# A change to a kernel

A Trainium2 kernel in raw Bass. Each change is traced through the code before it is run; then its result is given, and at the end why.

## The inputs

From the reference program:

~~~python
D_MODEL = 1024
BATCH = 1
SEQ = 256
DEPTH = 2
N_MIXERS = 4
EPS = 1e-6
F32 = jnp.float32
OUT_SCALE = 0.5
A_HEADS = 4
A_DQK = 128
A_DV = 256
A_CHUNK = 64
A_IN = 2 * A_HEADS * A_DQK + 2 * A_HEADS * A_DV + 2 * A_HEADS
B_HEADS = 8
B_DH = 128
B_BLOCK = 256
B_TOPK = 3
B_QBLOCK = 128
ROPE_THETA = 500000.0
ROPE_DIMS = B_DH // 4
B_IN = 3 * B_HEADS * B_DH
C_HEADS = 4
C_DK = D_MODEL // C_HEADS
C_DV = 2 * C_DK
C_CHUNK = 128
C_ROPE_THETA = 10000.0
C_IN = 2 * C_HEADS * C_DK + 2 * C_HEADS * C_DV
D_RNN = D_MODEL
D_BLOCKS = 4
D_BW = D_RNN // D_BLOCKS
D_CONV = 4
LRU_C = 8.0
D_FF = ((8 * D_MODEL // 3 + 255) // 256) * 256
N_LAYERS_A = len(range(0, DEPTH, N_MIXERS))
N_LAYERS_B = len(range(1, DEPTH, N_MIXERS))
N_LAYERS_C = len(range(2, DEPTH, N_MIXERS))
N_LAYERS_D = len(range(3, DEPTH, N_MIXERS))
DEPTH_2 = 1
HEAD_DIM = 64
ROPE_THETA_2 = 10000.0
RMS_EPS = 1e-6
NEG_INF = -1e30
BLOCK = 128
A_Q_HEADS = 8
A_KV_HEADS = 2
A_GROUP = A_Q_HEADS // A_KV_HEADS
def setup_inputs(seed=0):
    out = dict(first_inputs(seed))
    for name, value in second_inputs(seed + 1).items():
        if name != "x":
            out[name + "_2"] = value
    return out
def setup_inputs(seed=0):
    import zlib
    import numpy as np
    out = dict(_drawn_inputs(seed))
    spreads = {}
    factors = {'norm_mix': 3.448,
     'norm_ffn': 3.502,
     'a_g_out': 7.305,
     'b_g_q': 8.0,
     'b_g_k': 8.0,
     'sink_a_2': 8.0,
     'qn_a_2': 21.551,
     'kn_a_2': 8.0,
     'conv_b_2': 25.464,
     'filt_f1_2': 14.333,
     'qn_c_2': 3.26,
     'kn_c_2': 3.014,
     'lam_q1_2': 22.335,
     'lam_q2_2': 17.674,
     'subln_c_2': 20.346,
     'filt_b2_2': 2.686,
     'filt_f2_2': 8.0,
     'hy_d_2': 4.791,
     'lam_k2_2': 3.092,
     'norm2_g_2': 8.0}
    for name, (base, spread) in spreads.items():
        noise = np.random.default_rng([zlib.crc32(name.encode()), seed]).standard_normal(out[name].shape)
        drawn = base * np.exp(spread * noise) if base else spread * noise
        out[name] = jnp.asarray(drawn.astype(out[name].dtype))
    for name, factor in factors.items():
        out[name] = (out[name] * factor).astype(out[name].dtype)
    return out
~~~

## The kernel

This version passes the check below. Parts that the changes do not touch are left out, as marked.

~~~python
from contextlib import ExitStack
import math
import numpy as np
import concourse.bass as bass
from concourse import mybir
F32 = mybir.dt.float32
F32R = mybir.dt.float32r
I32 = mybir.dt.int32
ALU = mybir.AluOpType
ACT = mybir.ActivationFunctionType
AXX = mybir.AxisListType.X
P = 128
S = 256
NT = S // P
DM = 1024
# ... lines 16 to 21 stand in the diff
FB = DFF // 256
AH, ADK, ADV = 4, 128, 256
BH, BD, BROT = 8, 128, 32
HW = 512
WQ, CH = 8, 4
HD = 64
# ... lines 28 to 36 left out
U_A = 0
U_AO = U_A + 4 * N_IN_A
U_F0 = U_AO + KT
FFN_UNITS = 4 + 6 * (FB - 1) + 2
U_B = U_F0 + FFN_UNITS
U_BO = U_B + 4 * N_IN_B
U_F1 = U_BO + KT
U_C = U_F1 + FFN_UNITS
# ... lines 45 to 55 left out
IN_BLOCKS = ([(U_A + 4 * i, 512, 2 * (i % 2)) for i in range(6)]
# ... lines 57 to 62 left out
ACT_BLOCKS = {4, 5} | set(range(12, 26))
ACT_EVACS = [sum(2 if j in ACT_BLOCKS else 1 for j in range(i + 1)) for i in range(len(IN_BLOCKS))]
# ... lines 65 to 70 left out
B_SCORE = (4, 5, 4, 5, 0, 0, 0, 0)
# ... lines 72 to 79 left out
CONSTS = {}
# ... lines 81 to 84 left out
    CONSTS[_name] = (_at, _n)
    _at += _n
N_CONST = _at
# ... lines 88 to 129 left out
def decay_table():
    pos = np.arange(S, dtype=np.float32)
    t = (pos / np.float32(S - 1)).astype(np.float32)
    lo, hi = math.log(1e-2) / 1.5, math.log(1e-2) / 0.3
    deltas = np.abs(np.linspace(lo, hi, HW, dtype=np.float32))
# ... lines 135 to 140 left out
for _name, _n in (("bg", 8), ("gq", BD), ("gk", BD), ("qa", HD), ("ka", HD), ("qc", HD), ("kc", HD),
# ... lines 142 to 147 left out
def build(nc, D, out):
    with ExitStack() as ctx:
        def sb(name, shape, dt=F32):
            return ctx.enter_context(nc.sbuf_tensor(name, shape, dt))
        sems = {}
        def sem(name):
            if name not in sems:
# ... lines 155 to 163 stand in the diff
        brh = sb("brh", [P, 4, S], F32R)
        brl = sb("brl", [P, 4, S], F32R)
        hid = sb("hid", [P, NT, 256])
        sil = sb("sil", [P, NT, 256])
        con = sb("con", [P, N_CONST])
# ... lines 169 to 177 stand in the diff
        rq_a = sb("rq_a", [P, 64])
        rq_t = sb("rq_t", [P, 64])
        sm = sb("sm", [P, 512])
        work_at = -(-nc.sbuf_base // 32) * 32
        work = sb("work", [P, N_WORK])
        obh = nc.alloc_sbuf_tensor_at("obh", [P, 4, S], F32R, offset=work_at + 4 * 4608)
        obl = nc.alloc_sbuf_tensor_at("obl", [P, 4, S], F32R, offset=work_at + 4 * (W_H + 1024))
        ps = [ctx.enter_context(nc.psum_tensor(f"ps{i}", [P, 512], F32)) for i in range(8)]
        def C(name):
            o, n = CONSTS[name]
            return con[:, o:o + n]
        def R(name):
            o, n = PRM[name]
            return prm[:, o:o + n]
        def W(o, n):
            return work[:, o:o + n]
        ident = C("ident")
# ... lines 195 to 201 left out
        A_qk = W(0, 2048).rearrange("p (t n) -> p t n", t=NT)
# ... lines 203 to 218 left out
        fw1 = work[0:33, 12824:12824 + 64]
# ... lines 220 to 225 left out
        glog = sm[:, 368:384].rearrange("p (t c) -> p t c", t=NT)
# ... lines 227 to 267 left out
        def tap(name, n):
            c = TAPS[name] + n
            return gcol[:, c:c + 1]
        raw_loaded = [sem(f"raw_loaded{i}") for i in range(RING)]
        hi_ready, lo_ready, unit_used = sem("hi_ready"), sem("lo_ready"), sem("unit_used")
        turned, turned_hi, turned_lo = sem("turned"), sem("turned_hi"), sem("turned_lo")
        x_ready, ssq_ready, rstd_ready = sem("x_ready"), sem("ssq_ready"), sem("rstd_ready")
        half_used = sem("half_used")
# ... lines 276 to 285 stand in the diff
            xv = D["x"][0].rearrange("(t p) n -> p t n", p=P)
            for t in range(NT):
                nc.sync.dma_start(x[:, t, :], xv[:, t, :]).then_inc(sem(f"x_loaded{t}"), 16)
            def load(u, halves):
                if u >= RING:
                    sp.wait_ge(unit_used, u - RING + 1)
                for dst, src in halves:
# ... lines 293 to 301 stand in the diff
                    load(u0 + k, [(v[:, nb, :], w[k * P:(k + 1) * P, nb * 512:(nb + 1) * 512])
                                  for nb in range(2)])
            def load_ffn(u0, gate_w, gate_n0, up_w, up_n0, down_w):
                gv = gate_w.rearrange("(k p) n -> p k n", p=P)
# ... lines 306 to 312 stand in the diff
                    load(u0 + i, up((u0 + i) % RING, i, 0))
                with sp.Fori(1, FB) as j:
                    for c in range(6):
                        slot = (u0 + 4 + c) % RING
                        sp.wait_ge(unit_used, 6 * j + (u0 - 2 + c - RING + 1))
                        if c < 4:
                            pairs = up(slot, c, j * 256)
                        else:
                            v = unit_view(raw, slot, 512)
                            src = dv[:, bass.ds(2 * j + (c - 6), 1), :]
                            pairs = [(v[:, nb:nb + 1, :], src[:, :, nb * 512:(nb + 1) * 512]) for nb in range(2)]
                        for dst, s in pairs:
                            nc.sync.dma_start(dst, s).then_inc(raw_loaded[slot], 16)
                for k in range(2):
                    u = u0 + 4 + 6 * (FB - 1) + k
                    v = unit_view(raw, u % RING, 512)
                    load(u, [(v[:, nb, :], down_w[(2 * FB - 2 + k) * P:(2 * FB - 1 + k) * P, nb * 512:(nb + 1) * 512])
                             for nb in range(2)])
            load_in(U_A, D["a_w_in"][0], 0)
            sp.wait_ge(sem("cleared"), 2)
            rows = [("ffn", D["norm_ffn"].rearrange("l (k p) -> (l k) p", p=P), P),
# ... lines 334 to 355 left out
            for i, (c0, w) in enumerate(C_COLS):
                load_in(U_C + 4 * i, w2, c0, w)
# ... lines 358 to 360 left out
            load_out(U_OA, D["w_oa_2"][0], 4)
            load_in(U_GC, w2, 5888)
            load_in(U_GC + 4, w2, 6400)
            load_out(U_OB, D["w_ob_2"][0], 4)
            load_out(U_OC, D["w_oc_2"][0], 4)
            load_out(U_W, D["w_out_2"][0], KT)
            load_ffn(U_F2, D["ffn_w1_2"][0], 0, D["ffn_w3_2"][0], 0, D["ffn_w2_2"][0])
# ... lines 368 to 372 left out
                    .then_inc(sem("stored"), 16)
            sp.wait_ge(sem("stored"), 64)
        @block.gpsimd
        def _(pool):
            nc.gpsimd.dma_start(fw1, D["filt_w1_2"][0]).then_inc(sem("filt_loaded"), 16)
# ... lines 378 to 396 stand in the diff
            def filter_fold(o):
                pool.wait_ge(sem("f_sq"), 4 * o + 4)
                nc.gpsimd.tensor_tensor(A_sq[:, :, 0, :], A_sq[:, :, 0, :], A_sq[:, :, 1, :], ALU.add)\
                    .then_inc(sem("f_sum"), 1)
                pool.wait_ge(sem("f_sum"), 2 * o + 1)
                nc.gpsimd.tensor_tensor(A_sq[:, 0, 0, :], A_sq[:, 0, 0, :], A_sq[:, 1, 0, :], ALU.add)\
                    .then_inc(sem("f_sum"), 1)
            for i in range(4):
                pool.wait_ge(sem("ed_ready"), 2 * i + 2)
                cut = [N_FIRST + (N_CONST - N_FIRST) * j // 4 for j in (i, i + 1)]
                nc.gpsimd.dma_start(con[:, cut[0]:cut[1]], D["consts"][:, cut[0]:cut[1]]).then_inc(sem("con2_loaded"), 16)
# ... lines 408 to 410 left out
        def _(act):
# ... lines 412 to 417 left out
            nc.scalar.dma_start(con[:, 0:P], D["consts"][:, 0:P]).then_inc(sem("ident_loaded"), 16)
            act.wait_ge(sem("cleared"), 2)
            mix = D["norm_mix"].rearrange("l (k p) -> (l k) p", p=P)
            nc.scalar.dma_start(grow[0:mix.shape[0], :], mix).then_inc(sem("mix_loaded"), 16)
            for name, src in (("w", D["conv_w_2"][0].rearrange("j (m p) -> (j m) p", p=P)),
                              ("b", D["conv_b_2"].rearrange("l (m p) -> (l m) p", p=P)),
                              ("d", D["hy_d_2"][0].rearrange("o (m p) -> (o m) p", p=P))):
                r = TAPS[name]
                nc.scalar.dma_start(grow[r:r + src.shape[0], :], src).then_inc(sem("taps_loaded"), 16)
            fed = [0]
            def split_hi(slot, loaded, w=512):
                act.wait_ge(raw_loaded[slot], loaded)
# ... lines 430 to 436 stand in the diff
                    act.wait_ge(turned, 4 * use + p + 1)
                    for f in range(2):
                        a_(ath[:, 2 * p + f, :], ps[T_OF[use][p]][:, f * S:(f + 1) * S], ACT.Copy,
                           scale=scale(2 * p + f)).then_inc(turned_hi, 1)
            def squares(n):
# ... lines 442 to 447 left out
            def evac(i, dst, func=ACT.Copy, n=0, tiles=(0,), scale=None):
                u0, w, bk = IN_BLOCKS[i]
                act.wait_ge(unit_used, u0 + 4)
                act.wait_ge(rstd_ready, n + 1)
                for t in tiles:
                    src = ps[bk + t][:, 0:w]
                    if len(dst(t).shape) == 3:
                        src = src.rearrange("p (h n) -> p h n", h=dst(t).shape[1])
                    a_(dst(t), src, func,
                       scale=(rstd if scale is None else scale)[:, n, t:t + 1]).then_inc(evac_act, 1)
            def ffn(n, u0, norm):
                def silu(wait_units):
                    act.wait_ge(unit_used, wait_units)
                    for t in range(NT):
                        a_(sil[:, t, :], ps[t][:, 0:256], ACT.Silu, scale=rstd[:, norm, t:t + 1])\
                            .then_inc(sil_ready, 1)
                def turn(count, at=0):
                    act.wait_ge(hid_T, count)
                    a_(brh[:, at:at + 2, :], ps[2][:, :].rearrange("p (f t) -> p f t", f=2), ACT.Copy)\
                        .then_inc(hid_hi, 1)
                feed(u0 + 5)
                act.wait_ge(rstd_ready, norm + 1)
                act.wait_ge(sem("first_tile"), n + 1)
                a_(sil[:, 0, :], ps[0][:, 0:256], ACT.Silu, scale=rstd[:, norm, 0:1]).then_inc(sil_ready, 1)
                act.wait_ge(unit_used, u0 + 4)
                a_(sil[:, 1, :], ps[1][:, 0:256], ACT.Silu, scale=rstd[:, norm, 1:2]).then_inc(sil_ready, 1)
# ... lines 474 to 480 stand in the diff
                    for c in range(5, 7):
                        split(c)
                    silu(6 * j + (u0 - 2 + 4))
                last = u0 + 4 + 6 * (FB - 1)
                fed[0] = last + 1
# ... lines 486 to 488 left out
            def stage(use, scale, n, u0, ahead=4):
                feed(u0 + 3)
                turn_hi(use, scale, (0, 1))
                feed(u0 + 4)
                turn_hi(use, scale, (2, 3))
                feed(u0 + ahead)
                squares(n)
            act.wait_ge(sem("cols_turned"), 1)
            a_(gcol[:, 0:16], ps[6][:, 0:16], ACT.Copy).then_inc(sem("gcol_ready"), 1)
            act.wait_ge(sem("gcol_ready"), 1)
            def mix_gain(f):
                return gcol[:, GROWS["mix"] + f:GROWS["mix"] + f + 1]
            turn_hi(0, mix_gain, (0,))
            feed(1)
            nc.scalar.dma_start(con[:, P:N_FIRST], D["consts"][:, P:N_FIRST]).then_inc(sem("con1_loaded"), 16)
            turn_hi(0, mix_gain, (1, 2, 3))
            feed(3 + AHEAD)
            squares(0)
# ... lines 507 to 518 stand in the diff
                    a_(dst[:, 2 * c:2 * c + 2, :], ps[4 + c][:, :].rearrange("p (h t) -> p h t", h=2), ACT.Copy)\
                        .then_inc(sem("a_qk_copied"), 1)
            copy_qk(A_qT, 0)
            act.wait_ge(sem("g_abs"), 1)
            link(a_(gate[:, 3, :], gate[:, 2, :], ACT.Exp, scale=-1.0))
            a_(gate[:, 2, :], gate[:, 3, :], ACT.Ln, bias=1.0).then_inc(sem("g_ln"), 1)
            act.wait_ge(sem("f_arg"), 2)
# ... lines 526 to 529 left out
            a_(gate[:, 7, :], gate[:, 3, :], ACT.Exp, scale=-1.0).then_inc(sem("g_em"), 1)
# ... lines 531 to 533 left out
            def evac_v(i, b):
                u0, w, bk = IN_BLOCKS[i]
                act.wait_ge(unit_used, u0 + 4)
                a_(v_dst(b)(0), ps[bk][:, :].rearrange("p (h n) -> p h n", h=2), ACT.Copy,
                   scale=rstd[:, 0, 0:1]).then_inc(evac_act, 1)
# ... lines 539 to 558 left out
            def a_weights(h):
                act.wait_ge(sem("a_d_ready"), h + 1)
                a_(A_D[:, h % 2, :], A_D[:, h % 2, :], ACT.Exp, scale=-1.0).then_inc(sem("a_e_ready"), 1)
# ... lines 562 to 564 left out
            def odd_copy(i):
# ... lines 566 to 568 left out
                a_(A_odd[:, i % 2, :], ps[2 * (i % 2) + 1][:, :], ACT.Copy).then_inc(sem("odd_copied"), 1)
# ... lines 570 to 597 left out
            def b_squares(b):
                dst, half = (B_q, b) if b < 2 else (B_k, b - 2)
                act.wait_ge(evac_dve, DVE_EVACS[6 + b])
                act.wait_ge(evac_act, ACT_EVACS[6 + b])
# ... lines 602 to 606 left out
            def b_copy(b):
# ... lines 608 to 611 left out
                a_(dst[:, 4 * half:4 * half + 2, :], ps[4 + 2 * (b % 2)][:, :].rearrange("p (h t) -> p h t", h=2),
                   ACT.Copy, scale=gcol[:, g:g + 1]).then_inc(sem("b_copied_act"), 1)
# ... lines 614 to 634 left out
            def b_pt(h):
                act.wait_ge(sem("b_p_turned"), h + 1)
                a_(B_PT[:, h % 2, :], ps[B_TURN[h]][:, 0:384], ACT.Copy).then_inc(sem("b_pt"), 1)
            def b_out(h):
                act.wait_ge(sem("b_pv"), h + 1)
                dst = brh if h < 4 else ath
                a_(dst[:, h, :], ps[B_PV[h]][:, 0:S], ACT.Copy).then_inc(sem("b_out_hi"), 1)
# ... lines 642 to 656 left out
            def h_conv(c):
                dst = h_v if c == 0 else h_x[:, c - 1]
                for b in range(2):
                    act.wait_ge(sem("h_turned"), 2 * c + b + 1)
                    for m in (2 * b, 2 * b + 1):
                        a_(dst[:, m, :], ps[4 + b][:, (m % 2) * S:(m % 2 + 1) * S], ACT.Identity,
                           scale=tap("w", 12 + 4 * c + m), bias=tap("b", 4 * c + m)).then_inc(sem("h_mid"), 1)
            def h_back(o):
                for t in range(NT):
                    act.wait_ge(sem("h_backed"), NT * o + t + 1)
                    a_(C_vt[:, t, :], ps[(6, 4)[o] + t][:, :], ACT.Copy).then_inc(sem("h_tok"), 1)
            def h_odd(o):
                for kind in range(2):
                    act.wait_ge(sem("h_fwd"), 2 * o + kind + 1)
                    a_(h_o[:, kind, :], ps[5 + 2 * kind][:, :], ACT.Copy).then_inc(sem("h_odd"), 1)
# ... lines 672 to 690 left out
            act.wait_ge(evac_act, ACT_EVACS[15])
# ... lines 692 to 709 left out
            a_(C_kT[:, 0:2, :], ps[6][:, :].rearrange("p (h t) -> p h t", h=2), ACT.Copy).then_inc(sem("c_w_copied"), 1)
            feed(U_C + 32)
            evac(18, lambda t: C_pd[:, t, 512:1024], n=4, tiles=(0, 1))
            def gate_evac(i, half):
                u0, w, bk = IN_BLOCKS[i]
                dst = C_th if i in (22, 23) else C_th2
                act.wait_ge(unit_used, u0 + 4)
                for t in range(NT):
                    a_(dst[:, t, half * 512:(half + 1) * 512], ps[bk + t][:, :], ACT.Tanh,
                       scale=rhalf[:, 4, t:t + 1]).then_inc(evac_act, 1)
            def w_exp(h):
# ... lines 721 to 725 left out
                a_(c[:, 6:8], c[:, 2:4], ACT.Exp, bias=R("sink")[:, h:h + 1]).then_inc(sem("w_exp"), 1)
            def w_pt(h):
# ... lines 728 to 730 left out
                a_(C_PT[:, h % 2, :], ps[6 + h % 2][:, :], ACT.Copy).then_inc(sem("w_pt"), 1)
            def w_out(i):
                act.wait_ge(sem("w_pv"), i + 1)
                a_(brh[:, i, :], ps[2 + i % 2][:, 0:S], ACT.Copy).then_inc(sem("w_out_hi"), 1)
# ... lines 735 to 740 left out
            a_(obh[:, :, :], h_v, ACT.Copy).then_inc(sem("h_hi"), 1)
            for i in range(WQ // 2):
# ... lines 743 to 745 left out
                if i == 0:
                    act.wait_ge(evac_act, ACT_EVACS[18])
# ... lines 748 to 758 left out
            def d_copy(c):
                act.wait_ge(sem("d_turned"), c + 1)
                for hh in range(2):
                    a_((D_qT, D_kT)[c][:, 2 * hh:2 * hh + 2, :],
                       ps[(2, 6)[c] + hh][:, :].rearrange("p (h t) -> p h t", h=2), ACT.Copy).then_inc(sem("d_copied"), 1)
# ... lines 764 to 769 left out
            def d_exp(h, comps=(0, 1)):
                act.wait_ge(sem("d_max"), h + 1)
                c = sm[:, 208 + 32 * (h % 2):]
                for comp in comps:
                    for t in range(NT):
                        i = 2 * comp + t
                        a_(C_L[:, 2 * (h % 2) + comp, t * S:(t + 1) * S],
                           ps[D_SCORE[h % 2] + comp][:, t * S:(t + 1) * S], ACT.Exp,
                           scale=c[:, 4 + i:5 + i], bias=c[:, 8 + i:9 + i], accum_out=c[:, 12 + i:13 + i])\
                            .then_inc(sem("d_exp"), 1)
            def d_pt(h):
                act.wait_ge(sem("d_p_turned"), h + 1)
                a_(C_PT[:, h % 2, :], ps[6][:, :], ACT.Copy).then_inc(sem("d_pt"), 1)
            def d_out(h):
# ... lines 784 to 787 left out
                a_(C_oc[:, :, h * P:(h + 1) * P], ps[7][:, 0:S].rearrange("p (t n) -> p t n", t=NT),
                   ACT.Copy).then_inc(sem("d_oc"), 1)
# ... lines 790 to 806 left out
            for p in range(2):
                act.wait_ge(sem("c_turned"), p + 1)
                a_(brh[:, 2 * p:2 * p + 2, :], ps[6 + p][:, :].rearrange("p (f t) -> p f t", f=2), ACT.Copy,
                   scale=sm[:, 280:281]).then_inc(sem("c_hi"), 1)
# ... lines 811 to 817 left out
        def _(dve):
# ... lines 819 to 825 left out
            def split_lo(slot, ready, w=512):
                dve.wait_ge(hi_ready, ready)
                v_.tensor_tensor(unit_view(wlo, slot, w), unit_view(raw, slot, w), unit_view(whi, slot, w),
                                 ALU.subtract).then_inc(lo_ready, 1)
# ... lines 830 to 833 left out
            def turn_lo(use, scale, pairs=range(4)):
                for p in pairs:
                    dve.wait_ge(turned_hi, 8 * use + 2 * p + 2)
# ... lines 837 to 853 left out
            def row_scale(n):
# ... lines 855 to 857 left out
                v_.tensor_scalar(rhalf[:, n, :], rstd[:, n, :], 0.5, None, ALU.mult).then_inc(rstd_ready, 1)
                dve.wait_ge(rstd_ready, n + 1)
            def evac(i, dst, n=0):
                u0, w, bk = IN_BLOCKS[i]
                dve.wait_ge(unit_used, u0 + 4)
                src = ps[bk + 1][:, 0:w]
                if len(dst.shape) == 3:
                    src = src.rearrange("p (h n) -> p h n", h=dst.shape[1])
                v_.tensor_scalar(dst, src, rstd[:, n, 1:2], None, ALU.mult).then_inc(evac_dve, 1)
# ... lines 867 to 880 left out
            def ffn(n, u0, norm):
# ... lines 882 to 886 left out
                def turn(count, at=0):
                    dve.wait_ge(hid_hi, count)
                    v_.tensor_tensor(brl[:, at:at + 2, :], ps[2][:, :].rearrange("p (f t) -> p f t", f=2), brh[:, at:at + 2, :],
                                     ALU.subtract).then_inc(hid_lo, 1)
# ... lines 891 to 907 left out
            def turns(arg, k, cos, red):
                link(v_.tensor_scalar(k, arg, 1.0 / TWO_PI, 0.25 if cos else 0.0, ALU.mult, ALU.add))
                link(v_.tensor_scalar(k, k, MAGIC, MAGIC, ALU.add, ALU.subtract))
# ... lines 911 to 917 left out
            v_.memset(grow[:, :], 0.0).then_inc(sem("cleared"), 1)
            v_.memset(A_v[:, :, :, ADV:ADV + 1], 1.0).then_inc(sem("cleared"), 1)
            v_.memset(A_o[:, :, :, ADV:ADV + 1], 0.0).then_inc(sem("cleared"), 1)
            v_.memset(sign[0:64, :], 1.0).then_inc(sem("sign_set"), 1)
            v_.memset(sign[64:P, :], -1.0).then_inc(sem("sign_set"), 1)
            turn_lo(0, lambda f: gcol[:, GROWS["mix"] + f:GROWS["mix"] + f + 1], (0,))
# ... lines 924 to 933 stand in the diff
            feed(8 + AHEAD)
            def filter_arg(i, bk):
                dve.wait_ge(sem("f_mm"), i + 1)
                dve.wait_ge(sem("gcol_ready"), 2)
                b, f = GROWS["b1"] + 2 * i, GROWS["f1"] + 2 * i
                if i:
                    dve.wait_ge(sem("f_hidden"), i)
                n = (64, P)[i]
# ... lines 942 to 956 stand in the diff
            dve.wait_ge(sem("g_rows"), 2)
            v_.scalar_tensor_tensor(gate[:, 2, :], gate[:, 1, :], -1.0, gate[:, 1, :], ALU.mult, ALU.max)\
                .then_inc(sem("g_abs"), 1)
            filter_arg(1, 6)
            dve.wait_ge(sem("g_ln"), 1)
            link(v_.scalar_tensor_tensor(gate[:, 1, :], gate[:, 1, :], 0.0, gate[:, 2, :], ALU.min, ALU.subtract))
            dve.wait_ge(sem("con1_loaded"), 16)
            link(v_.tensor_tensor_scan(gate[:, 4, :], con[0:4, CONSTS["ones"][0]:CONSTS["ones"][0] + 1]
                                       .to_broadcast([4, S]), gate[:, 1, :], 0.0, ALU.mult, ALU.add))
            link(v_.tensor_tensor(gate[:, 5, :], gate[:, 0, :], gate[:, 4, :], ALU.subtract))
# ... lines 967 to 973 left out
            evac(2, A_v[:, 1, 0:2, 0:ADV])
# ... lines 975 to 998 left out
            def a_dist(h):
# ... lines 1000 to 1004 left out
                v_.scalar_tensor_tensor(A_D[:, h % 2, 0:S], mb[:, 0:S], am[:, 0, h:h + 1], maskA,
                                        ALU.subtract, ALU.max).then_inc(sem("a_d0"), 1)
# ... lines 1007 to 1015 left out
            def a_num(h):
                dve.wait_ge(sem("cleared"), 4)
                dve.wait_ge(evac_act, ACT_EVACS[4 + h // 2])
# ... lines 1019 to 1023 left out
            def spectrum(i):
# ... lines 1025 to 1028 left out
                if kind == 0:
                    v_.tensor_tensor(H[:, o, 1, :], even, odd, ALU.subtract).then_inc(sem("spec_ready"), 1)
                else:
                    v_.tensor_tensor(H[:, o, 3, :], odd, even, ALU.subtract).then_inc(sem("spec_ready"), 1)
# ... lines 1033 to 1105 left out
            v_.memset(gcol[0:BROT, GROWS["gq"]:GROWS["gk"] + 1], 1.0).then_inc(sem("b_gains"), 1)
# ... lines 1107 to 1120 left out
            def b_rotate(b):
                dst, half = (B_q, b) if b < 2 else (B_k, b - 2)
                kind = b // 2
                dve.wait_ge(evac_act, ACT_EVACS[6 + b])
                dve.wait_ge(evac_dve, DVE_EVACS[6 + b])
# ... lines 1126 to 1157 left out
            def b_copy(b):
# ... lines 1159 to 1161 left out
                v_.tensor_scalar(dst[:, 4 * half + 2:4 * half + 4, :],
                                 ps[5 + 2 * (b % 2)][:, :].rearrange("p (h t) -> p h t", h=2),
                                 gcol[:, g:g + 1], None, ALU.mult).then_inc(sem("b_copied_dve"), 1)
# ... lines 1165 to 1208 left out
            def b_out(h):
                dve.wait_ge(sem("b_out_hi"), h + 1)
                hi, lo = (brh, brl) if h < 4 else (ath, atl)
                v_.tensor_tensor(lo[:, h, :], ps[B_PV[h]][:, 0:S], hi[:, h, :], ALU.subtract).then_inc(sem("b_out_lo"), 1)
# ... lines 1213 to 1273 left out
            def spectral(o):
                for kind in range(2):
# ... lines 1276 to 1278 left out
                    if kind == 0:
                        v_.tensor_tensor(h_u[:, 1, :], even, odd, ALU.subtract).then_inc(sem("h_folded"), 1)
                    else:
                        v_.tensor_tensor(h_u[:, 3, :], odd, even, ALU.subtract).then_inc(sem("h_folded"), 1)
# ... lines 1283 to 1289 left out
            def spectral_end(o):
                dve.wait_ge(sem("h_prod"), 6 * o + 4)
                v_.tensor_tensor(h_w[:, 0:2, :], h_w[:, 0:2, :], h_w[:, 2:4, :], ALU.subtract).then_inc(sem("h_parts"), 1)
# ... lines 1293 to 1295 left out
                v_.tensor_tensor(h_w[:, 3, :], h_w[:, 0, :], h_w[:, 1, :], ALU.subtract).then_inc(sem("h_y"), 1)
                v_.tensor_tensor(h_u[:, 2, :], h_u[:, 0, :], h_u[:, 1, :], ALU.subtract).then_inc(sem("h_prod"), 1)
# ... lines 1298 to 1379 left out
            def d_sines(t):
                y, z = d_halves(t)
                for kind in range(2):
                    for lo in (0, HD // 2):
                        hi = lo + HD // 2
# ... lines 1385 to 1416 left out
            v_.tensor_tensor(obl[:, :, :], h_v, obh[:, :, :], ALU.subtract).then_inc(sem("h_lo"), 1)
# ... lines 1418 to 1454 left out
            def merge(b, banks, u_last, halves=(0, 1), tiles=range(NT)):
                gate = (C_th2, C_th, C_th2)[b]
                dve.wait_ge(evac_act, ACT_EVACS[21 + 2 * b])
                for nb in halves:
                    if b == 2 and nb == 0:
                        dve.wait_ge(half_used, 5)
                    else:
                        dve.wait_ge(unit_used, u_last)
                    for t in tiles:
                        th = gate[:, t, nb * 512:(nb + 1) * 512]
                        m = C_mg[:, t, nb * 512:(nb + 1) * 512]
                        bk = ps[banks[2 * nb + t]][:, :]
                        if b == 0:
                            v_.scalar_tensor_tensor(m, th, 1.0, bk, ALU.add, ALU.mult).then_inc(sem("merged"), 1)
# ... lines 1469 to 1528 left out
            for p in range(2):
                dve.wait_ge(sem("c_hi"), p + 1)
                v_.scalar_tensor_tensor(brl[:, 2 * p:2 * p + 2, :], ps[6 + p][:, :].rearrange("p (f t) -> p f t", f=2),
                                        sm[:, 280:281], brh[:, 2 * p:2 * p + 2, :], ALU.mult, ALU.subtract)\
# ... lines 1533 to 1544 left out
            stage(7, lambda f: gcol[:, GROWS["n2"] + f:GROWS["n2"] + f + 1], 6, U_F2, 5, W_BANKS)
            ffn(2, U_F2, 5)
            residual(0, half_used, 7)
            residual(1, unit_used, U_END)
        @block.tensor
        def _(pe):
            mm = nc.tensor.matmul
            def split_mm(dst, h, lo, rh, rl, start, stop):
# ... lines 1553 to 1559 stand in the diff
                rh, rl = unit_view(whi, slot, w), unit_view(wlo, slot, w)
                parts = ((0, 0), (1, 0), (0, 1), (1, 1))
                for kk, t in parts:
                    if empty is not None and kk == 0:
# ... lines 1564 to 1579 stand in the diff
                pe.wait_ge(hi_ready, ready)
                rh, rl = unit_view(whi, slot, 512), unit_view(wlo, slot, 512)
                for nb in range(2):
                    for t in range(NT):
                        if last_bank is not None and (nb, t) == (1, NT - 1):
                            last_bank()
                        o = ps[banks[2 * nb + t]][:, :]
                        mm(o, act_h[:, k, t * P:(t + 1) * P], rh[:, nb, :], start=first, stop=False)
                        mm(o, act_l[:, k, t * P:(t + 1) * P], rh[:, nb, :], start=False, stop=False)
                pe.wait_ge(lo_ready, ready)
                for nb in range(2):
                    for t in range(NT):
                        ins = mm(ps[banks[2 * nb + t]][:, :], act_h[:, k, t * P:(t + 1) * P], rl[:, nb, :],
                                 start=False, stop=last)
                ins.then_inc(unit_used, 1)
            def down_end(us, acts, banks=DOWN_BANKS, between=None, need=None):
                for nb in range(2):
                    for i, (u, k, first, last) in enumerate(us):
                        if nb == 0:
                            pe.wait_ge(lo_ready, u + 1)
                            if need is not None:
                                need(i)
                        slot = u % RING
                        rh, rl = unit_view(whi, slot, 512), unit_view(wlo, slot, 512)
                        for t in range(NT):
                            if nb and between and (i, t) in between:
                                between[i, t]()
                            ins = split_mm(ps[banks[2 * nb + t]][:, :], acts[0][:, k, t * P:(t + 1) * P],
                                           acts[1][:, k, t * P:(t + 1) * P], rh[:, nb, :], rl[:, nb, :], first, last)
                        if nb:
                            ins.then_inc(unit_used, 1)
                        elif last:
# ... lines 1612 to 1618 stand in the diff
                    if back >= 0:
# ... lines 1620 to 1627 stand in the diff
            def turn(src, ready, use=0, pairs=range(4)):
                for p in pairs:
                    ready(p)
                    for f in range(2):
                        for t in range(NT):
                            c = (2 * p + f) * P
                            ins = nc.tensor.transpose(ps[T_OF[use][p]][:, f * S + t * P:f * S + (t + 1) * P],
                                                      src(t)[:, c:c + P], ident)
                    ins.then_inc(turned, 1)
            def x_sum(r):
                def ready(p):
                    pe.wait_ge(x_ready, 4 * r + 2 * (p // 2 + 1))
                return ready
            def x_turn(r, pairs):
                turn(lambda t: x[:, t, :], x_sum(r), (2, 3, 4, 5, 7)[r], pairs)
            def ffn(n, u0, use, r):
# ... lines 1644 to 1650 left out
                def ffn_down(j, k2, wait, slot, ready, first, last):
# ... lines 1652 to 1655 left out
                for c, t in ((0, 0), (0, 1), (1, 0), (1, 1), (2, 0), (3, 0), (2, 1), (3, 1)):
                    if (c, t) == (1, 0):
                        x_turn(r, (2, 3))
                    if c not in seen:
                        seen.add(c)
                        pe.wait_ge(turned_lo, 8 * use + 2 * (c + 1))
                        pe.wait_ge(lo_ready, u0 + c + 1)
                    slot = (u0 + c) % RING
                    rh, rl = unit_view(whi, slot, 512), unit_view(wlo, slot, 512)
# ... lines 1665 to 1668 left out
                    if t == 1:
                        ins.then_inc(unit_used, 1)
                    elif c == 3:
                        ins.then_inc(sem("first_tile"), 1)
                def body(j, first, early=False):
                    for c in range(6):
                        slot = (u0 + 4 + c) % RING
                        ready = 6 * j + (u0 - 2 + c + 1)
# ... lines 1677 to 1696 left out
            for _ in range(5):
                mm(ps[7][:, 0:S], hid[:, 0, 0:P], hid[:, 0, :], start=True, stop=True)
            pe.wait_ge(sem("ident_loaded"), 16)
            pe.wait_ge(sem("mix_loaded"), 16)
            nc.tensor.transpose(ps[6][:, 0:16], grow[0:16, :], con[0:16, 0:16]).then_inc(sem("cols_turned"), 1)
            for t in range(NT):
                pe.wait_ge(sem(f"x_loaded{t}"), 16)
                for p in range(4):
                    for f in range(2):
                        c = (2 * p + f) * P
                        ins = nc.tensor.transpose(ps[TBANKS[p]][:, f * S + t * P:f * S + (t + 1) * P],
                                                  x[:, t, c:c + P], ident)
                    if t == NT - 1:
                        ins.then_inc(turned, 1)
# ... lines 1711 to 1731 stand in the diff
                        ins = nc.tensor.transpose(ps[4 + h // 2][:, (h % 2) * S + t * P:(h % 2) * S + (t + 1) * P],
                                                  A_qk[:, t, c0 + h * ADK:c0 + (h + 1) * ADK], ident)
# ... lines 1734 to 1748 stand in the diff
            pe.wait_ge(evac_dve, DVE_EVACS[1])
            pe.wait_ge(sem("a_qk_copied"), 2)
            turn_qk(512, 1)
            units(2, 2, 4)
            def filter3(i):
# ... lines 1754 to 1758 left out
                for d in range(2):
                    rows = slice(64 * d, 64 * d + 64)
                    ins = mm(ps[(4, 6)[q] + d][:, :], fil[rows, 3, :].rearrange("p (j q) -> p q j", q=2)[:, q, :],
                             A_ws[rows, o, :], start=True, stop=True)
                ins.then_inc(sem("f3"), 1)
            def filter_norm(o):
                pe.wait_ge(sem("f_sum"), 2 * o + 2)
                if o:
                    pe.wait_ge(evac_act, ACT_EVACS[4])
                for c in range(4):
                    ins = mm(ps[(4, 0)[o]][:, c:c + 1], A_sq[:, 0, 0, c * P:(c + 1) * P], C("ones")[:, 0:1],
# ... lines 1770 to 1775 left out
            pe.wait_ge(sem("f_arg"), 2)
# ... lines 1777 to 1799 left out
            def spectrum(i):
                o, kind = divmod(i, 2)
                if i < 2:
                    pe.wait_ge(sem("con2_loaded"), 64)
                    pe.wait_ge(evac_act, ACT_EVACS[4 + i])
# ... lines 1805 to 1810 left out
            def a_pv(h):
                pe.wait_ge(sem("a_p_ready"), h + 1)
                pe.wait_ge(sem("a_d_ready"), h + 1)
                pe.wait_ge(evac_act, ACT_EVACS[3])
                pe.wait_ge(evac_dve, DVE_EVACS[3])
# ... lines 1816 to 1892 left out
            def b_scores(h):
# ... lines 1894 to 1896 left out
                if h == 4:
                    pe.wait_ge(evac_act, ACT_EVACS[10])
                elif h >= 2:
                    pe.wait_ge(sem("b_l"), 2 * (h if h > 4 else h - 1))
                bk = ps[B_SCORE[h]]
# ... lines 1902 to 1904 left out
            def b_p_turn(h):
                pe.wait_ge(sem("b_p"), 2 * h + 2)
                if h == 4:
                    pe.wait_ge(evac_act, ACT_EVACS[11])
# ... lines 1909 to 1913 left out
            def b_pv(h):
                pe.wait_ge(sem("b_pt"), h + 1)
                v_block = 10 if h < 4 else 11
                pe.wait_ge(evac_act, ACT_EVACS[v_block])
                pe.wait_ge(evac_dve, DVE_EVACS[v_block])
# ... lines 1919 to 1949 left out
            def h_turn(c):
                pe.wait_ge(evac_act, ACT_EVACS[H_BLOCKS[c]])
# ... lines 1952 to 2043 left out
            def w_pv(i):
# ... lines 2045 to 2047 left out
                if i == 0:
                    pe.wait_ge(evac_act, ACT_EVACS[18])
# ... lines 2050 to 2151 left out
            pe.wait_ge(evac_act, ACT_EVACS[25])
# ... lines 2153 to 2177 left out
def kernel(**inputs):
# ... lines 2179 to 2181 left out
    arrays, D = {}, {}
# ... lines 2183 to 2186 left out
    for key, a in arrays.items():
        D[key[3:]] = nc.dram_tensor(key, a.shape, mybir.dt.from_np(a.dtype), kind="ExternalInput").ap()
# ... lines 2189 to 2192 left out
~~~

## The check

Each version is built for the chip and then run in the instruction-level simulator with its race detector on. The run must end, and the outputs must be finite and agree with the reference within bounds. A version can fail by a data race, a semaphore race, a deadlock, NaN or inf, wrong values, a read of memory that it has not written, or a refusal by the build. The simulator fills memory that was never written with NaN and refuses most reads of bytes that still belong to an earlier tile. The race detector takes semaphore waits and drains, with what follows from them, as order. Queue order serves between TensorE's matmuls and transposes, except in the row-tile case below; on another engine it does not order a compute instruction's write after an earlier compute instruction's read, whatever the distance. It also counts as data races, when nothing orders them, two engines on one PSUM bank and 32-partition quadrant, reads included; two matmuls from different row tiles of one tiling mode into one bank and quadrant; and two Pool instructions in which different Q7 cores both read or both write the same 16 partitions, the cores being counted from each operand's start partition. A wait on an engine's compute instruction covers its earlier compute instructions. Most reads of SBUF or PSUM bytes last written under another tensor's name are refused, padding included.

## Change 1, to the kernel above

~~~diff
--- before.py
+++ after.py
@@ -16,6 +16,8 @@
 KT = DM // P
 EPS = 1e-6
 UNIT = 1024
+GATES = 8
+SLOT = UNIT + 2 * GATES
 RING = 6
 AHEAD = 1
 DFF = 2816
@@ -155,9 +157,9 @@
                 sems[name] = ctx.enter_context(nc.semaphore(name))
             return sems[name]
         ring_at = -(-nc.sbuf_base // 32) * 32
-        raw = sb("raw", [P, RING, UNIT])
-        wlo = nc.alloc_sbuf_tensor_at("wlo", [P, RING, UNIT], F32R, offset=ring_at)
-        whi = sb("whi", [P, RING, UNIT], F32R)
+        raw = sb("raw", [P, RING, SLOT])
+        wlo = nc.alloc_sbuf_tensor_at("wlo", [P, RING, SLOT], F32R, offset=ring_at)
+        whi = sb("whi", [P, RING, SLOT], F32R)
         x = sb("x", [P, NT, DM])
         ath = sb("ath", [P, KT, S], F32R)
         atl = sb("atl", [P, KT, S], F32R)
@@ -169,9 +171,6 @@
         prm = sb("prm", [P, N_PRM])
         grow = sb("grow", [P, P])
         gcol = sb("gcol", [P, P])
-        wg = sb("wg", [P, KT, 8])
-        wgh = sb("wgh", [P, KT, 8], F32R)
-        wgl = sb("wgl", [P, KT, 8], F32R)
         ssq = sb("ssq", [P, 6, NT])
         rstd = sb("rstd", [P, 6, NT])
         rhalf = sb("rhalf", [P, 6, NT])
@@ -276,10 +275,14 @@
         evac_act, evac_dve = sem("evac_act"), sem("evac_dve")
         hid_T, hid_hi, hid_lo = sem("hid_T"), sem("hid_hi"), sem("hid_lo")
         sil_ready, hid_ready = sem("sil_ready"), sem("hid_ready")
+        GATE_UNITS = range(U_A + 4, U_A + 8)
         def unit_view(tile, slot, w):
-            return tile[:, slot, :].rearrange("p (k n) -> p k n", k=2)[:, :, 0:w]
+            n = max(w, 512)
+            return tile[:, slot, 0:2 * n].rearrange("p (k n) -> p k n", k=2)[:, :, 0:w]
+        def loaded(u):
+            return 32 * (u // RING + 1) + (16 if any(g <= u and (u - g) % RING == 0 for g in GATE_UNITS) else 0)
         def unit_width(u):
-            return 256 if U_C + 12 <= u < U_C + 16 else 512
+            return 256 if U_C + 12 <= u < U_C + 16 else 512 + GATES if u in GATE_UNITS else 512
         block = ctx.enter_context(nc.Block())
         @block.sync
         def _(sp):
@@ -293,9 +296,12 @@
                     nc.sync.dma_start(dst, src).then_inc(raw_loaded[u % RING], 16)
             def load_in(u0, w, n0, nw=512):
                 for i in range(4):
-                    v = unit_view(raw, (u0 + i) % RING, nw)
-                    load(u0 + i, [(v[:, kk, :], w[(2 * i + kk) * P:(2 * i + kk + 1) * P, n0:n0 + nw])
+                    v = unit_view(raw, (u0 + i) % RING, unit_width(u0 + i))
+                    load(u0 + i, [(v[:, kk, 0:nw], w[(2 * i + kk) * P:(2 * i + kk + 1) * P, n0:n0 + nw])
                                   for kk in range(2)])
+                    if u0 + i in GATE_UNITS:
+                        nc.sync.dma_start(v[:, :, 512:], w.rearrange("(k p) n -> p k n", p=P)[:, 2 * i:2 * i + 2, 3072:])\
+                            .then_inc(raw_loaded[(u0 + i) % RING], 16)
             def load_out(u0, w, n):
                 for k in range(n):
                     v = unit_view(raw, (u0 + k) % RING, 512)
@@ -306,7 +312,7 @@
                 uv = up_w.rearrange("(k p) n -> p k n", p=P)
                 dv = down_w.rearrange("(k p) n -> p k n", p=P)
                 def up(slot, i, n):
-                    dst = raw[:, slot, :].rearrange("p (k n) -> p k n", k=2)
+                    dst = unit_view(raw, slot, 512)
                     return [(dst[:, :, 0:256], gv[:, 2 * i:2 * i + 2, bass.ds(n + gate_n0, 256)]),
                             (dst[:, :, 256:512], uv[:, 2 * i:2 * i + 2, bass.ds(n + up_n0, 256)])]
                 for i in range(4):
@@ -378,19 +384,17 @@
             nc.gpsimd.dma_start(fw2.rearrange("p (a n) -> p a n", a=2),
                                 D["filt_w2_2"][0].unsqueeze(1).to_broadcast([HD, 2, HD])).then_inc(sem("filt_loaded"), 16)
             pool.wait_ge(raw_loaded[0], 32)
-            nc.gpsimd.dma_start(wg[:, :, :], D["a_w_in"][0].rearrange("(k p) n -> p k n", p=P)[:, :, 3072:3080])\
-                .then_inc(sem("wg_loaded"), 16)
             for name, src in (("bg", "a_b_gates"), ("gq", "b_g_q"), ("gk", "b_g_k"), ("qa", "qn_a_2"),
                               ("ka", "kn_a_2"), ("qc", "qn_c_2"), ("kc", "kn_c_2"), ("sink", "sink_a_2"),
                               ("lq1", "lam_q1_2"), ("lk1", "lam_k1_2"), ("lq2", "lam_q2_2"), ("lk2", "lam_k2_2")):
                 n = PRM[name][1]
                 nc.gpsimd.dma_start(R(name), D[src][0:1, :].to_broadcast([P, n])).then_inc(sem("prm_loaded"), 16)
-            pool.wait_ge(raw_loaded[0], 64)
+            pool.wait_ge(raw_loaded[0], loaded(RING + 0))
             pool.wait_ge(sem("filt_loaded"), 32)
             for half in range(2):
                 nc.gpsimd.dma_start(work[64 * half:64 * half + 64, 18968:18968 + 2048], D["filt_w3_2"][0])\
                     .then_inc(sem("filt_loaded"), 16)
-            pool.wait_ge(raw_loaded[1], 64)
+            pool.wait_ge(raw_loaded[1], loaded(RING + 1))
             nc.gpsimd.dma_start(A_dec, D["decay"]).then_inc(sem("decay_loaded"), 16)
             nc.gpsimd.dma_start(posi[:, :], D["positions"][0].rearrange("(t p) -> p t", p=P), allow_slow_non_contiguous=True)\
                 .then_inc(sem("pos_loaded"), 16)
@@ -430,7 +434,7 @@
                 a_(unit_view(whi, slot, w), unit_view(raw, slot, w), ACT.Copy).then_inc(hi_ready, 1)
             def feed(n):
                 for u in range(fed[0], n):
-                    split_hi(u % RING, 32 * (u // RING + 1), unit_width(u))
+                    split_hi(u % RING, loaded(u), unit_width(u))
                 fed[0] = max(fed[0], n)
             def turn_hi(use, scale, pairs=range(4)):
                 for p in pairs:
@@ -474,7 +478,7 @@
                 with act.Fori(1, FB) as j:
                     def split(c):
                         v = u0 + 4 + c
-                        split_hi(v % RING, 32 * j + 32 * (v // RING))
+                        split_hi(v % RING, 32 * j + loaded(v) - 32)
                     for c in range(1, 5):
                         split(c)
                     turn(j + FB * n)
@@ -507,12 +511,15 @@
             feed(5 + AHEAD)
             evac(0, lambda t: A_qk[:, t, 0:512])
             act.wait_ge(sem("cols_turned"), 2)
-            a_(gcol[:, 16:P], ps[7][:, 272:384], ACT.Copy).then_inc(sem("gcol_ready"), 1)
+            a_(gcol[:, 16:P], ps[5][:, 272:384], ACT.Copy).then_inc(sem("gcol_ready"), 1)
             feed(9 + AHEAD)
             act.wait_ge(sem("f_arg"), 1)
             a_(fil[0:64, 2, :], fil[0:64, 0, :], ACT.Sin).then_inc(sem("f_hidden"), 1)
             feed(11 + AHEAD)
-            evac(1, lambda t: A_qk[:, t, 512:1024])
+            act.wait_ge(unit_used, U_A + 8)
+            a_(A_qk[:, 0, 512:768], ps[2][:, 0:256], ACT.Copy, scale=rstd[:, 0, 0:1])
+            act.wait_ge(sem("glog"), 1)
+            a_(A_qk[:, 0, 768:1024], ps[6][:, 0:256], ACT.Copy, scale=rstd[:, 0, 0:1]).then_inc(evac_act, 1)
             def copy_qk(dst, n):
                 act.wait_ge(sem("a_qk_turned"), n + 1)
                 for c in range(2):
@@ -924,10 +931,6 @@
             feed(1)
             turn_lo(0, lambda f: gcol[:, GROWS["mix"] + f:GROWS["mix"] + f + 1], (1, 2, 3))
             feed(3 + AHEAD)
-            dve.wait_ge(sem("wg_loaded"), 16)
-            v_.tensor_copy(wgh[:, :, :], wg[:, :, :]).then_inc(sem("wg_split"), 1)
-            dve.wait_ge(sem("wg_split"), 1)
-            v_.tensor_tensor(wgl[:, :, :], wg[:, :, :], wgh[:, :, :], ALU.subtract).then_inc(sem("wg_split"), 1)
             row_scale(0)
             feed(5 + AHEAD)
             evac(0, A_qk[:, 1, 0:512])
@@ -942,15 +945,17 @@
                 link(v_.tensor_scalar(fil[0:n, 0, :], ps[bk][0:n, 0:S], gcol[0:n, b:b + 1], gcol[0:n, f:f + 1],
                                       ALU.add, ALU.mult))
                 turns(fil[0:n, 0, :], fil[0:n, 1, :], False, fil[0:n, 0, :]).then_inc(sem("f_arg"), 1)
-            filter_arg(0, 7)
+            filter_arg(0, 5)
             feed(11)
-            dve.wait_ge(sem("gl_ready"), 2)
+            dve.wait_ge(unit_used, U_A + 8)
             dve.wait_ge(sem("prm_loaded"), 16 * len(PRM))
             for t in range(NT):
-                v_.scalar_tensor_tensor(glog[:, t, :], ps[(6, 5)[t]][:, 0:8], rstd[:, 0, t:t + 1], R("bg"),
+                v_.scalar_tensor_tensor(glog[:, t, :], ps[6 + t][:, 256:256 + GATES], rstd[:, 0, t:t + 1], R("bg"),
                                         ALU.mult, ALU.add).then_inc(sem("glog"), 1)
+            v_.tensor_scalar(A_qk[:, 1, 768:1024], ps[7][:, 0:256], rstd[:, 0, 1:2], None, ALU.mult)\
+                .then_inc(sem("right_copied"), 1)
+            v_.tensor_scalar(A_qk[:, 1, 512:768], ps[3][:, 0:256], rstd[:, 0, 1:2], None, ALU.mult).then_inc(evac_dve, 1)
             feed(11 + AHEAD)
-            evac(1, A_qk[:, 1, 512:1024])
             dve.wait_ge(sem("gl_turned"), 1)
             v_.tensor_copy(gate[:, 0, :], ps[7][0:4, 0:S]).then_inc(sem("g_rows"), 1)
             v_.tensor_copy(gate[:, 1, :], ps[7][0:4, S:2 * S]).then_inc(sem("g_rows"), 1)
@@ -1553,7 +1558,7 @@
                 mm(dst, h, rh, start=start, stop=False)
                 mm(dst, h, rl, start=False, stop=False)
                 return mm(dst, lo, rh, start=False, stop=stop)
-            def up_unit(slot, i, bk, w, ready, turned_need=None, empty=None, beside=None):
+            def up_unit(slot, i, bk, w, ready, turned_need=None, empty=None):
                 if turned_need is not None:
                     pe.wait_ge(turned_lo, turned_need)
                 pe.wait_ge(hi_ready, ready)
@@ -1564,16 +1569,10 @@
                         pe.wait_ge(hid_ready, empty + t + 1)
                     k = 2 * i + kk
                     mm(ps[bk + t][:, 0:w], ath[:, k, t * P:(t + 1) * P], rh[:, kk, :], start=k == 0, stop=False)
-                    if beside is not None:
-                        beside(k, t, 0)
                     mm(ps[bk + t][:, 0:w], atl[:, k, t * P:(t + 1) * P], rh[:, kk, :], start=False, stop=False)
-                    if beside is not None:
-                        beside(k, t, 1)
                 pe.wait_ge(lo_ready, ready)
                 for kk, t in parts:
                     k = 2 * i + kk
-                    if beside is not None:
-                        beside(k, t, 2)
                     ins = mm(ps[bk + t][:, 0:w], ath[:, k, t * P:(t + 1) * P], rl[:, kk, :], start=False, stop=k == KT - 1)
                 ins.then_inc(unit_used, 1)
             def down_unit(slot, k, first, last, ready, act_h, act_l, banks=DOWN_BANKS, last_bank=None):
@@ -1612,7 +1611,7 @@
                             ins.then_inc(half_used, 1)
             def by_pairs(turn_pair):
                 return {(1, 0): lambda: turn_pair((0,)), (1, 1): lambda: turn_pair((1,))}
-            def units(i, lo=0, hi=4, use=None, beside=None):
+            def units(i, lo=0, hi=4, use=None):
                 u0, w, bk = IN_BLOCKS[i]
                 if lo == 0:
                     back = BACK[i]
@@ -1620,8 +1619,7 @@
                         pe.wait_ge(evac_act, ACT_EVACS[back])
                         pe.wait_ge(evac_dve, DVE_EVACS[back])
                 for c in range(lo, hi):
-                    up_unit((u0 + c) % RING, c, bk, w, u0 + c + 1, None if use is None else 8 * use + 2 * (c + 1),
-                            beside=beside)
+                    up_unit((u0 + c) % RING, c, bk, w, u0 + c + 1, None if use is None else 8 * use + 2 * (c + 1))
             def down(u0, n, act_h, act_l, banks=DOWN_BANKS, ends=True):
                 for k in range(n):
                     down_unit((u0 + k) % RING, k, k == 0, ends and k == n - 1, u0 + k + 1, act_h, act_l, banks)
@@ -1711,21 +1709,33 @@
             units(0, use=0)
             pe.wait_ge(sem("grow_loaded"), 16 * (len(GROWS) - 1))
             pe.wait_ge(sem("taps_loaded"), 48)
-            nc.tensor.transpose(ps[7][:, 256:384], grow[:, :], ident).then_inc(sem("cols_turned"), 1)
-            def gate_products(k, t, part):
-                act = (ath, atl, ath)[part][:, k, t * P:(t + 1) * P]
-                ins = mm(ps[(6, 5)[t]][:, 0:8], act, (wgh, wgh, wgl)[part][:, k, :],
-                         start=(k == 0 and part == 0), stop=(k == KT - 1 and part == 2))
-                if k == KT - 1 and part == 2:
-                    ins.then_inc(sem("gl_ready"), 1)
-            pe.wait_ge(sem("wg_split"), 2)
-            units(1, 0, 2, beside=gate_products)
+            nc.tensor.transpose(ps[5][:, 256:384], grow[:, :], ident).then_inc(sem("cols_turned"), 1)
+            def gate_units(lo, hi):
+                for c in range(lo, hi):
+                    u = U_A + 4 + c
+                    slot = u % RING
+                    rh, rl = unit_view(whi, slot, 512 + GATES), unit_view(wlo, slot, 512 + GATES)
+                    pe.wait_ge(hi_ready, u + 1)
+                    for kk, t in ((0, 0), (1, 0), (0, 1), (1, 1)):
+                        k = 2 * c + kk
+                        for act, first in ((ath, k == 0), (atl, False)):
+                            a = act[:, k, t * P:(t + 1) * P]
+                            mm(ps[2 + t][:, 0:256], a, rh[:, kk, 0:256], start=first, stop=False)
+                            mm(ps[6 + t][:, 0:256 + GATES], a, rh[:, kk, 256:], start=first, stop=False)
+                    pe.wait_ge(lo_ready, u + 1)
+                    for kk, t in ((0, 0), (1, 0), (0, 1), (1, 1)):
+                        k = 2 * c + kk
+                        a = ath[:, k, t * P:(t + 1) * P]
+                        mm(ps[2 + t][:, 0:256], a, rl[:, kk, 0:256], start=False, stop=k == KT - 1)
+                        ins = mm(ps[6 + t][:, 0:256 + GATES], a, rl[:, kk, 256:], start=False, stop=k == KT - 1)
+                    ins.then_inc(unit_used, 1)
+            gate_units(0, 2)
             pe.wait_ge(sem("gcol_ready"), 2)
             pe.wait_ge(sem("con1_loaded"), 16)
             pe.wait_ge(sem("filt_loaded"), 32)
-            mm(ps[7][0:64, 0:S], fw1, con[0:33, CONSTS["zT"][0]:CONSTS["zT"][0] + S],
+            mm(ps[5][0:64, 0:S], fw1, con[0:33, CONSTS["zT"][0]:CONSTS["zT"][0] + S],
                start=True, stop=True).then_inc(sem("f_mm"), 1)
-            units(1, 2, 4, beside=gate_products)
+            gate_units(2, 4)
             def turn_qk(c0, n):
                 for h in range(AH):
                     for t in range(NT):
@@ -1734,15 +1744,17 @@
                 ins.then_inc(sem("a_qk_turned"), 1)
             pe.wait_ge(evac_act, ACT_EVACS[0])
             pe.wait_ge(evac_dve, DVE_EVACS[0])
+            pe.wait_ge(sem("f_arg"), 1)
+            turn_qk(0, 0)
             pe.wait_ge(sem("glog"), 2)
-            turn_qk(0, 0)
-            pe.wait_ge(sem("f_arg"), 1)
+            pe.wait_ge(sem("right_copied"), 1)
             for g in range(2):
                 for t in range(NT):
                     ins = nc.tensor.transpose(ps[7][0:4, g * S + t * P:g * S + (t + 1) * P],
                                               glog[:, t, 4 * g:4 * g + 4], ident)
             ins.then_inc(sem("gl_turned"), 1)
             pe.wait_ge(sem("f_hidden"), 1)
+            pe.wait_ge(evac_act, ACT_EVACS[1])
             mm(ps[6][:, 0:S], fw2, fil[0:64, 2, :], start=True, stop=True).then_inc(sem("f_mm"), 1)
             units(2, 0, 2)
             pe.wait_ge(evac_act, ACT_EVACS[1])
~~~

### Trace

1. The hunks, in order.
 - Constants: `GATES = 8`, `SLOT = UNIT + 2 * GATES` = 1040.
 - Ring: `raw`, `wlo`, `whi` become [P, 6, 1040].
 - `wg`, `wgh`, `wgl` go.
 - `GATE_UNITS` = units 4 to 7; new `unit_view`, `loaded`, `unit_width`.
 - `load_in`: a third DMA for the gate units; the FFN `up` uses `unit_view`.
 - Pool: the `wg` load goes, two `raw_loaded` thresholds change.
 - ACT: `feed` and FFN `split` thresholds; `gcol` copied from bank 5; block 1 evacuated from banks 2 and 6.
 - DVE: the `wg` split goes; `filter_arg(0, 5)`; `glog` from banks 6 and 7; block 1 from banks 7 and 3; new `right_copied`.
 - PE: `beside` goes; `gate_units` writes banks 2, 3, 6, 7; grow transpose and first filter matmul move to bank 5; waits around `turn_qk` change.

2. Space. The two ring tensors each grow by 6 × 16 × 4 = 384 bytes, 768 in all. The three removed tensors held 3 × 8 × 8 × 4 = 768 bytes. The balance is zero, and `raw` is 24,960 bytes, a multiple of 32. `wlo` still sits at `ring_at` with `raw`'s exact size.

3. Views. For w = 520, n = 520 and the slice is 0:1040, so row k = 1 starts at 520. For w = 512 or 256, n = 512 and the slice is 0:1024, the old layout. `A_IN` is 1024 + 2048 + 8 = 3080, so `3072:` gives 8 columns, matching `v[:, :, 512:]`. Is any byte of the 1040 unwritten before `split_hi` reads it? The two main DMAs write 0:512 and 520:1032, the third writes 512:520 and 1032:1040. All are under the name `raw`; closed. DVE's `feed` body is left out; its `split_lo` takes a width and the 256-wide units already need one.

4. Do the `raw_loaded` counts match? Units 4, 5, 6, 7 use slots 4, 5, 0, 1.
 - Unit 0: 32. Unit 4: three DMAs, 48, and `loaded(4)` = 32 + 16.
 - Unit 6: 32 + 48 = 80, and `loaded(6)` = 64 + 16.
 - Unit 10 on slot 4: 48 + 32 = 80, and `loaded(10)` = 80. Unit 8 on slot 2: 64, no extra.
 - FFN loop, j = 1: `32 * j + loaded(v) - 32` = `loaded(v)`; each trip adds 32 to a slot, so j = 5 adds 128 and j = 10 adds 288.
 - Pool waits `loaded(6)` and `loaded(7)`, both 80.

 Can a later load fill an earlier count? The Trainium skill, on DMA semaphores, warns of exactly this when two DMAs in flight share one. Unit 10 is issued after `unit_used` >= 5, hence after PE used unit 4, hence after ACT saw 48. Unit 12 needs `unit_used` >= 7, after ACT saw 80. Each count is whole before the next load starts.

5. Ring reuse. The third DMA of unit 6 follows `load`'s `sp.wait_ge(unit_used, 1)` in SP's program, so PE has finished slot 0. PE's `lo_ready` and `hi_ready` waits cover ACT's and DVE's reads. Columns 1024:1040 of a slot have no other user.

6. The removed `wg_split` wait also ordered PE behind DVE's early PSUM reads. Are the transpose banks free without it? `units(0, use=0)` waits `turned_lo` up to 8 * 0 + 2 * 4 = 8, the last `turn_lo` of use 0, and each of those waited for `turned_hi`. ACT's read of `ps[6][:, 0:16]` precedes its `turn_hi`. Thus banks 2 to 7 are clear before `gate_units`; the warm-up matmuls on bank 7 are PE's own.

7. Bank 5. The grow transpose writes columns 256:384; ACT copies 272:384 to `gcol[:, 16:P]`, 112 columns, and increments `gcol_ready`. PE waits `gcol_ready` >= 2 before the filter matmul writes `ps[5][0:64, 0:S]`. DVE reads it after `f_mm` >= 1. `turn_qk(0, 0)` writes `ps[4 + h // 2]`, banks 4 and 5. Could it meet DVE's read of bank 5? The moved `pe.wait_ge(sem("f_arg"), 1)` now stands before it, and that increment comes after the read. Closed.

8. Arithmetic of `gate_units`. `start` is true for each bank once: c = 0, kk = 0, `ath`. Banks 2, 3, 6 and 7 hold separate groups, so one zero-region clear cannot hit another; the skill puts the clear at one bank by the written quadrants. For t = 0 the order is k = 0, 1, then 2, 3, and at the end 6, 7; `stop` falls on k = 7. Each bank gets hi·hi, lo·hi and hi·lo. `rh[:, kk, 256:]` is 264 wide, within 512 columns. Block columns 0:256 land in bank 2 + t, 256:512 in bank 6 + t columns 0:256, gates in 256:264. One `unit_used` per unit keeps the count at 8 after unit 7. The filter matmul between c = 1 and c = 2 touches bank 5 only.

9. Evacuation, where two engines meet. Both wait `unit_used` >= 8.
 - ACT: bank 2 into `A_qk[:, 0, 512:768]`, then `glog` >= 1, then bank 6 into 768:1024.
 - DVE: `glog` from bank 6, `glog` from bank 7, right half from bank 7, left from bank 3.

 Do ACT and DVE meet on bank 6? DVE's read is the first `glog` increment, which ACT awaits. Bank 7 is read by DVE alone. The first ACT copy has no increment, but `evac_act` on the next ACT instruction covers it. Block 1 is outside `ACT_BLOCKS`, so `ACT_EVACS[1]` = 2, one increment, as written. `evac_dve` likewise rises by one. `rstd` was awaited by ACT in `evac(0)` and by DVE in `row_scale`.

10. PE afterwards. Bank 7 is overwritten by the glog transposes after `glog` >= 2 and `right_copied` >= 1, so both DVE reads are done. Bank 6 takes the second filter matmul after `evac_act` >= 2, the ACT read, with DVE's covered by `glog`. `turn_qk(512, 1)` waits `evac_act` and `evac_dve` for block 1 and `a_qk_copied` >= 2. All four pieces of the block are in place.

11. Is there a cycle? ACT's `feed(12)` needs `f_arg` 1 and unit 11, hence `unit_used` >= 6. DVE gives `f_arg` after `f_mm` 1, which needs PE units 4 and 5 and `gcol_ready` 2, given before ACT's `feed(10)`. DVE's `feed(11)` needs `hi_ready` 11 from ACT after `f_arg`. PE's units 6 and 7 need only `lo_ready` 8, and DVE fed 9 before `filter_arg`. Then `glog`, ACT's evacuation, PE's bank 6 matmul follow in a line. No cycle.

12. Removed names. `wg_loaded`, `wg_split` and `gl_ready` have no printed waiter left. Operand rules: Pool gets no PSUM, each DVE instruction takes at most one PSUM tensor, and the added DMA writes only SBUF.

13. Nothing found. The riskiest new access is ACT's read of `ps[6][:, 0:256]` beside DVE's gate read in the same bank; `act.wait_ge(sem("glog"), 1)` closes it, and `evac_act` closes PE's overwrite. The remaining doubt is in left-out lines such as DVE's `feed`. The forecast is a pass.

Verdict before the run: it passes the check (chance of passing: 88 in 100).

### Result

The version passed the check.

## Why change 1 passed

A near version failed with a data race:

~~~text
PsumBankConflict: PSUM bank conflict (core 0): DVE READ(ps6) and the earlier Activation READ(ps6) both use PSUM bank 6, partitions 0-31, and nothing orders them: the earlier instruction is Activation instruction #33 and engine DVE is only synchronized with Activation instructions through #31.
Prior Instruction I-919 : ACT Activation wait:S[unit_used]>=8 out=[dt.float32@work_set+768:[[24112, 128], [1, 256]]] in=[dt.float32@ps6_set:[[512, 128], [1, 256]], 0, dt.float32@rstd_set:[[12, 128], [1, 1]], 0] func=ActivationFunctionType.Copy  update:S[right_copied]++1
[cut]
~~~

From that version to this one:

~~~diff
--- before.py
+++ after.py
@@ -518,6 +518,7 @@
             feed(11 + AHEAD)
             act.wait_ge(unit_used, U_A + 8)
-            a_(A_qk[:, 0, 768:1024], ps[6][:, 0:256], ACT.Copy, scale=rstd[:, 0, 0:1]).then_inc(sem("right_copied"), 1)
-            a_(A_qk[:, 0, 512:768], ps[2][:, 0:256], ACT.Copy, scale=rstd[:, 0, 0:1]).then_inc(evac_act, 1)
+            a_(A_qk[:, 0, 512:768], ps[2][:, 0:256], ACT.Copy, scale=rstd[:, 0, 0:1])
+            act.wait_ge(sem("glog"), 1)
+            a_(A_qk[:, 0, 768:1024], ps[6][:, 0:256], ACT.Copy, scale=rstd[:, 0, 0:1]).then_inc(evac_act, 1)
             def copy_qk(dst, n):
                 act.wait_ge(sem("a_qk_turned"), n + 1)
@@ -953,5 +954,5 @@
                                         ALU.mult, ALU.add).then_inc(sem("glog"), 1)
             v_.tensor_scalar(A_qk[:, 1, 768:1024], ps[7][:, 0:256], rstd[:, 0, 1:2], None, ALU.mult)\
-                .then_inc(sem("right_copied_dve"), 1)
+                .then_inc(sem("right_copied"), 1)
             v_.tensor_scalar(A_qk[:, 1, 512:768], ps[3][:, 0:256], rstd[:, 0, 1:2], None, ALU.mult).then_inc(evac_dve, 1)
             feed(11 + AHEAD)
@@ -1747,5 +1748,5 @@
             turn_qk(0, 0)
             pe.wait_ge(sem("glog"), 2)
-            pe.wait_ge(sem("right_copied_dve"), 1)
+            pe.wait_ge(sem("right_copied"), 1)
             for g in range(2):
                 for t in range(NT):
@@ -1754,5 +1755,5 @@
             ins.then_inc(sem("gl_turned"), 1)
             pe.wait_ge(sem("f_hidden"), 1)
-            pe.wait_ge(sem("right_copied"), 1)
+            pe.wait_ge(evac_act, ACT_EVACS[1])
             mm(ps[6][:, 0:S], fw2, fil[0:64, 2, :], start=True, stop=True).then_inc(sem("f_mm"), 1)
             units(2, 0, 2)
~~~

The riskiest place is bank 6, partitions 0-31 and the other quadrants alike. After `unit_used` reaches 8 it holds, for the first token tile, the right half of block 1 in columns 0:256 and the gate columns in 256:264, and two engines read it: DVE for `glog` at t = 0 (`ps[6 + t]`) and ACT for `A_qk[:, 0, 768:1024]`. Disjoint columns do not help. The check's rule counts reads of two engines on one bank and quadrant as a race, and the Trainium skill's PSUM page states the same for the chip.

`act.wait_ge(sem("glog"), 1)` keeps it right. The first `glog` increment sits on the DVE read of bank 6, so the ACT read follows it. The second DVE read is in bank 7, which ACT does not touch here.

The near version had no such wait: its ACT copy of bank 6 waited only for `unit_used` >= 8, which DVE awaited too, and nothing ordered the two reads. Its message names that pair, DVE READ(ps6) and Activation READ(ps6), and prints the ACT instruction with `wait:S[unit_used]>=8` and `update:S[right_copied]++1`. This version copies bank 2 first, then waits for `glog`, then reads bank 6. PE overwrites bank 6 only after `pe.wait_ge(evac_act, ACT_EVACS[1])`, whose increment is on that ACT read.

The trace in hindsight. The forecast was right. Step 9 decided it: it asked whether ACT and DVE meet on bank 6 and closed that with the `glog` wait, the line whose absence failed the near version. Step 3 rested on the left-out body of DVE's `feed`, as it says, and step 6 on the left-out increments of `turn_lo`. The pass settles, for the simulator, the split widths on DVE, the `loaded` counts and the order in step 11.

To carry over. When a matmul output is packed so that two engines evacuate different columns of one PSUM bank, check that a semaphore orders their reads against each other as well as against the matmul.
